# A change to a kernel

A Trainium2 kernel in raw Bass. Each change is traced through the code before it is run; then its result is given, and at the end why.

## The inputs

From the reference program:

~~~python
D_MODEL = 1024
BATCH = 1
SEQ = 512
DEPTH = 2
N_MIX_HEADS = 16
HEAD_DIM = D_MODEL // N_MIX_HEADS
N_HEADS_DIL = 6
DILATED_PAIRS = ((128, 1), (512, 4), (2048, 16))
N_HEADS_DIFF = 4
DIFF_QK_DIM = HEAD_DIM // 2
N_HEADS_SB = 6
D_MIX = (N_HEADS_DIL + N_HEADS_DIFF + N_HEADS_SB) * HEAD_DIM
IN_SIZES = (N_HEADS_DIL * HEAD_DIM,) * 3 + (N_HEADS_DIFF * 2 * DIFF_QK_DIM,) * 2 + (N_HEADS_DIFF * HEAD_DIM,) + (N_HEADS_SB * HEAD_DIM,) * 3
D_IN = sum(IN_SIZES)
D_FF = 2816
Q_BLOCK = 128
NORM_EPS = 1e-6
N_NORMS = 6
D_MIX_2 = D_MODEL
HG_WIDTH = D_MIX_2 // 2
HG_HEAD_DIM = 128
HG_HEADS = HG_WIDTH // HG_HEAD_DIM
HG_CHUNK = 64
NSA_WIDTH = D_MIX_2 - HG_WIDTH
NSA_HEAD_DIM = 64
NSA_HEADS = NSA_WIDTH // NSA_HEAD_DIM
NSA_KV_GROUPS = 2
NSA_HPG = NSA_HEADS // NSA_KV_GROUPS
CMP_BLOCK = 32
CMP_STRIDE = 16
CMP_HIDDEN = 128
SLC_BLOCK = 64
SLC_TOPK = 16
SLC_LOCAL = 2
WINDOW = 512
Q_BLOCK_2 = 64
N_BUCKETS = 32
MAX_DISTANCE = 128
ALPHA = (2.0 * DEPTH) ** 0.25
def setup_inputs(seed=0):
    out = dict(first_inputs(seed))
    for name, value in second_inputs(seed + 1).items():
        if name != "x":
            out[name + "_2"] = value
    return out
def setup_inputs(seed=0):
    import zlib
    import numpy as np
    out = dict(_drawn_inputs(seed))
    spreads = {}
    factors = {'diff_subln_gain': 3.321,
     'hg_lb_param_2': 4.544,
     'hg_norm_w_2': 8.0,
     'cmp_pos_k_2': 64.0,
     'cmp_pos_v_2': 47.011,
     'rel_bias_2': 8.0}
    for name, (base, spread) in spreads.items():
        noise = np.random.default_rng([zlib.crc32(name.encode()), seed]).standard_normal(out[name].shape)
        drawn = base * np.exp(spread * noise) if base else spread * noise
        out[name] = __import__('jax').numpy.asarray(drawn.astype(out[name].dtype))
    for name, factor in factors.items():
        out[name] = (out[name] * factor).astype(out[name].dtype)
    return out
~~~

## The kernel

This version passes the check below. Parts that the changes do not touch are left out, as marked.

~~~python
from contextlib import ExitStack
import math
import numpy as np
import concourse.bass as bass
from concourse import mybir
F32 = mybir.dt.float32
F32R = mybir.dt.float32r
BF16 = mybir.dt.bfloat16
ALU = mybir.AluOpType
ACT = mybir.ActivationFunctionType
AX_X = mybir.AxisListType.X
P = 128
# ... lines 13 to 50 left out
def build(nc, t):
    ctx = ExitStack()
    with ctx:
# ... lines 54 to 93 left out
        w_lo = sem("w_lo")
# ... lines 95 to 215 left out
        def landed(eng, n, i=0, per=0):
            eng.wait_ge(w_lo, i * per + (n + 1))
# ... lines 218 to 239 left out
        def load(eng, n, src, width, i=0, per=0):
            if per or n >= NSLOT:
                eng.wait_ge(w_lo, i * per + (n - NSLOT + 1))
# ... lines 243 to 270 left out
        def lo(eng, n, width=WIDE, i=0, per=0):
            if n >= total_slots[0] or per == 0 and n in by_vector:
                return
            if per == 0 and n - 1 in by_vector:
                eng.wait_ge(w_lo, n)
            eng.wait_ge(w_hi, i * per + (n + 1))
            h, l = parts_of(n, per)
            eng.tensor_tensor(l[:, 0:width], ring[:, n % NSLOT, 0:width], h[:, 0:width],
                              ALU.subtract).then_inc(w_lo, 1)
# ... lines 280 to 350 left out
        def vector_lo(eng, n):
            eng.wait_ge(w_hi, n + 1)
            eng.wait_ge(w_lo, n)
            h, l = parts_of(n)
            eng.tensor_tensor(l, ring[:, n % NSLOT, :], h, ALU.subtract).then_inc(w_lo, 1)
# ... lines 356 to 1179 left out
                eng.tensor_tensor(acc, bank[OUT_SQ[m % 2]][:, :], acc, ALU.add).then_inc(sq_used, 1)
            eng.wait_ge(early_out, KD)
            for m in range(KD):
                if m:
                    add(m - 1)
                eng.wait_ge(*tile_end(n_out + A1, B1, m, KD - 1))
                eng.tensor_tensor(yT[:, m, :], bank[4 + m % 2][:, :], early[:, m, :], ALU.add).then_inc(y_done, 1)
            eng.wait_ge(stat_ready, 4)
            eng.sem_inc(sq_used, 1)
        def pe_out(eng, n0, free, made, parts_h, parts_l):
            def col(m):
                free(eng, m)
                landed(eng, n0 + m)
                for kc in range(KD):
                    if m == 0 and made[kc]:
                        eng.wait_ge(*made[kc])
                    mm = product(eng, bank[4 + m % 2][:, :], n0 + m, kc * P, (kc + 1) * P,
                                 parts_h[kc], parts_l[kc], kc == 0, kc == KD - 1)
                mm.then_inc(slots_done, 1)
            for m in range(KD):
                col(m)
        found = {"slot_in0": 48, "slot_in1": 32, "w_hi": 4, "w_lo": 4, "slots_done": 3, "h_hi": KD, "h_ready": KD,
                 "xsq_ready": KD, "g_free": 2, "sq_used": 2, "y_done": 2}
        def start_layer(block):
            names = sorted(nsem, key=lambda name: nsem[name].num)
            cuts = [0] + [names.index([n for n in names if n in found][k]) for k in (3, 6, 9)] + [len(names)]
            def clear(eng, quarter):
                mine = names[cuts[quarter]:cuts[quarter + 1]]
                first = 0
                for k in range(1, len(mine) + 1):
                    if k == len(mine) or nsem[mine[k]].num != nsem[mine[k - 1]].num + 1:
                        eng.sem_clear(range(nsem[mine[first]].num, nsem[mine[k - 1]].num + 1))
                        first = k
                for name in mine:
                    if name in found:
                        eng.sem_inc(nsem[name], found[name])
            @block.sync
            def _(sp):
                clear(sp, 0)
            @block.scalar
            def _(act):
                clear(act, 1)
            @block.vector
            def _(dve):
                clear(dve, 2)
            @block.gpsimd
            def _(pool):
                clear(pool, 3)
        onehot, rb, rows8 = mix[0:33, 0:640], mix[0:33, 640:648], mix[0:8, 648:1288]
        def bias_table(first, count, step):
            return bass.AP(tensor=t["spread"].tensor, offset=first * 640 + P - 1,
                           ap=[[NSA * 640 - 1, P], [step * 640, count], [1, S]])
        spares.add(2)
        ahead.add(1)
        by_vector.update((0, 1))
        def pe_first(eng):
            def high(n, kc, v, first=False):
                return eng.matmul(bank[JOINT_BANKS[n]][:, :], parts_of(n)[0][:, kc * P:(kc + 1) * P], v[:, kc, :],
                                  start=first, stop=False, skip_group_check=True)
            def low(n, kc):
                return eng.matmul(bank[JOINT_BANKS[n]][:, :], parts_of(n)[1][:, kc * P:(kc + 1) * P], hH[:, kc, :],
                                  start=False, stop=(kc == KD - 1), skip_group_check=True)
            eng.wait_ge(w_hi, 1)
            for kc in range(KD + 1):
                if kc < KD:
                    eng.wait_ge(h_hi, kc + 1)
                    high(0, kc, hH, kc == 0)
                if kc:
                    if kc == 1:
                        landed(eng, 0)
                    eng.wait_ge(h_ready, kc)
                    high(0, kc - 1, hL)
                    mm = low(0, kc - 1)
            mm.then_inc(slots_done, 1)
            for n in (1, 2):
                eng.wait_ge(w_hi, n + 1)
                for kc in range(KD):
                    high(n, kc, hH, kc == 0)
                    high(n, kc, hL)
                landed(eng, n)
# ... lines 1260 to 1266 stand in the diff
                    if m < 2:
                        load(sp, m, t["first"][m, :, :], WIDE)
                    sp.dma_start(xT[:, 2 * m:2 * m + 2, :], t["xT"][:, 2 * m:2 * m + 2, :]).then_inc(x_in[m], 16)
                sp.wait_ge(c_done, 2)
                sp.dma_start(t["row"], rows8).then_inc(w_in1, 16)
                sp.dma_start(mats[:, :, :], t["mats"]).then_inc(par_in, 16)
                for n in range(2, 5):
                    load(sp, n, t["first"][n, :, :], WIDE)
                sp.wait_ge(w_in1, 16)
                sp.dma_start(t["spread"], t["row"].unsqueeze(0).broadcast_to([P, NSA, 640])).then_inc(bias_out, 16)
                slot_sem(sp, 4)
            @block.tensor
            def _(pe):
                pe.wait_ge(tab_in, 48)
                for n, c in enumerate((0, 320)):
                    pe.matmul(bank[4 + n][0:8, 0:320], rb, onehot[:, c:c + 320], start=True, stop=True).then_inc(c_out, 1)
                pe_first(pe)
            @block.scalar
            def _(act):
                act.dma_start(onehot, t["onehot"]).then_inc(tab_in, 16)
                act.dma_start(rb[0:32, :], t["rel_bias"]).then_inc(tab_in, 16)
                act.dma_start(rb[32:33, :], t["one8"]).then_inc(tab_in, 16)
                act.dma_start(gnext, t["gfirst"]).then_inc(x_in[0], 16)
                act.preload_act_table_set(EXP_LN)
                hi(act, 0)
                for m in range(KD):
                    if m == 2:
                        hi(act, 1)
                    act.wait_ge(x_in[m // 2], 16 if m // 2 else 32)
                    act.activation(hH[:, m, :], xT[:, m, :], ACT.Copy, scale=gnext[:, m:m + 1]).then_inc(h_hi, 1)
                hi(act, 2)
                for m in range(KD):
                    act.activation(yT[:, m, :], xT[:, m, :], ACT.Square).then_inc(xsq_ready, 1)
                hi(act, 3)
            @block.vector
            def _(dve):
                for n, c in enumerate((0, 320)):
                    dve.wait_ge(c_out, n + 1)
                    dve.tensor_copy(rows8[:, c:c + 320], bank[4 + n][0:8, 0:320]).then_inc(c_done, 1)
                dve.wait_ge(w_hi, 1)
                dve.tensor_tensor(parts_of(0)[1], ring[:, 0, :], parts_of(0)[0], ALU.subtract).then_inc(w_lo, 1)
                for m in range(KD):
                    rest(dve, 0, m, gnext)
                vector_lo(dve, 1)
                dve.wait_ge(par_in, 16)
                dve.tensor_copy(matsb[:, 0, :], ident)
                dve.tensor_copy(matsb[:, 1, :], mats[:, MASK, :])
                dve.tensor_copy(negR[:, 0, :], negL)
                dve.tensor_copy(negR[:, 1, :], negones)
# ... lines 1316 to 1323 stand in the diff
        n_ffn0, n_in = 0, FFN_SLOTS
        n_out = n_in + N_IN
        n_ffn1 = n_out + KD
        n_next = n_ffn1 + FFN_SLOTS
        total_slots[0] = n_next + 4
        spares.update((2, n_ffn1 + 2))
        by_vector.update((n_in - 1, n_in, n_in + 1, n_in + 2, n_in + 3, n_ffn1 + 2, n_ffn1 + 3, n_next + 2, n_next + 3))
        ahead.update((1, n_in, n_ffn1 + 1, n_next + 1))
        def place(v, k):
            return v[:, k:k + 2, :].rearrange("p c s -> p (c s)")
        placed.update({n_in + 1: (place(guL, 4), place(guL, 6), n_in - 2),
                       n_in + 2: (place(guH, 5), place(guH, 7), n_in - 1),
                       n_ffn1: (place(guH, 16), place(guH, 18), n_out + A1),
                       n_next: (place(guH, 0), place(guH, 2), n_next - 2),
                       n_next + 2: (place(guH, 4), place(guH, 6), n_next - 2)})
# ... lines 1339 to 1345 stand in the diff
                    sp.dma_start(small[:, 98:100], of_layer(layer, "subg")).then_inc(par_in, 16)
                    sp.dma_start(lam_in[:, 0:129], of_layer(layer, "lam")).then_inc(par_in, 16)
                    sp.dma_start(gnext, of_layer(layer, "gnext")).then_inc(par_in, 16)
                    stream(sp, layer, t["w8_1"], 5, A - 5, n_ffn0 + 5, WIDE)
                    stream_down(sp, layer, t["down_1"], 0, n_ffn0 + A)
                    stream(sp, layer, t["w8_1"], A, 4, n_in, WIDE)
                    sp.wait_ge(slots_done, n_in)
                    sp.dma_start(tab1, t["table1"]).then_inc(tab_in, 16)
                    stream(sp, layer, t["w8_1"], A + 4, N_IN + KD - 4, n_in + 4, WIDE)
                    stream(sp, layer, t["w8_1"], A + N_IN + KD, A, n_ffn1, WIDE)
                    stream_down(sp, layer, t["down_1"], B, n_ffn1 + A)
                    stream(sp, layer, t["next_1"], 0, 5, n_next, WIDE)
                    slot_sem(sp, n_next + 4)
                @block.tensor
                def _(pe):
                    pe_ffn(pe, 0, n_ffn0, 0, rms_free(0), stat=0, halves=0)
                    pe_proj_T(pe, n_in, 0, T_FIRST, T_IN, h0=8, stat=1)
                    pe_proj_N(pe, n_in + T_FIRST, V_BANKS[0], after={2: (ln_ready, 3), 3: (r_steps, 1)})
                    pe.wait_ge(tp_free, T_FIRST)
                    pe_proj_N(pe, n_in + T_FIRST + 4, V_BANKS[1], taken=(0, 1, 2, 3))
                    pe_soft(pe)
                    pe_stick(pe)
                    pe_out1(pe)
                    pe_stat_out(pe, 1, 1, 4, 7)
                    pe_ffn(pe, 1, n_ffn1, 16, rms_free(2), stat=2)
                    pe_stat_out(pe, 2, 0, 4, 3)
                    joint_of(pe, n_next, 24, JOINT_BANKS if layer < DEPTH - 1 else (0, 2, 7))
                @block.scalar
                def _(act):
                    act_ffn(act, 0, 0, n_ffn0, 0, halves=True)
                    act.wait_ge(par_in, 64)
                    act_leave_halves(act, n_in - 1, n_in, 0, 1, gcol[:, 16:24])
                    hi(act, n_in + 4)
                    act.wait_ge(stat_ready, 3)
                    act.activation(rlog, bank[3][:, 0:NT], ACT.Ln, bias=EPS_RMS).then_inc(r_steps, 1)
                    act_root(act, 2, EPS_RMS)
                    act.wait_ge(r_steps, 1)
                    act.activation(rcol, rlog, ACT.Exp, scale=-0.5).then_inc(r_steps, 1)
                    act_hi(act, n_in + 5, T_FIRST + 5)
                    act.wait_ge(seq, 4)
                    act.activation(lamtmp[:, 2:4], lamtmp[:, 0:2], ACT.Exp).then_inc(par_ready, 1)
                    act_soft(act)
                    act_stick(act)
                    act_out1(act)
                    act_root(act, 3, EPS_RMS)
                    act_split(act, 8, gcol[:, 32:40], n_ffn1 + 3)
                    act_ffn(act, 1, 2, n_ffn1, 4)
                    act_split(act, 16, gnext, n_next + 3)
                @block.vector
                def _(dve):
                    sum_x_squares(dve, 0)
                    dve.wait_ge(par_in, 64)
                    dve.tensor_scalar(ghalf, gcol, 0.5, None, ALU.mult).then_inc(seq, 1)
                    dve.tensor_tensor(lamprod, lam_in[:, 0:64].rearrange("p (a n) -> p a n", a=2),
                                      lam_in[:, 64:128].rearrange("p (a n) -> p a n", a=2), ALU.mult).then_inc(seq, 1)
                    dve.wait_ge(seq, 2)
                    dve.tensor_reduce(lamtmp[:, 0:2], lamprod, AX_X, ALU.add).then_inc(seq, 1)
                    dve.tensor_scalar(subg, subg, small[:, 99:100], None, ALU.mult).then_inc(seq, 1)
                    dve.wait_ge(seq, 4)
                    dve.wait_ge(rs_ready, 1)
                    dve_ffn(dve, 0, n_ffn0, True)
                    dve_ys(dve, 0, halves=True)
                    vector_lo(dve, n_in - 1)
                    vector_lo(dve, n_in)
                    dve_leave_halves(dve, n_in, 0, 1, ghalf[:, 8:16], 8, gcol[:, 16:24])
                    vector_lo(dve, n_in + 3)
                    sum_x_squares(dve, 1)
                    dve.wait_ge(rs_ready, 3)
                    for j in range(T_FIRST):
                        dve_proj_T(dve, j)
                    dve.wait_ge(r_steps, 2)
                    dve_proj_N(dve, n_in + T_FIRST, V_BANKS[0], V1[:, :, 0:512], scale=rcol)
                    dve_proj_N(dve, n_in + T_FIRST + 4, V_BANKS[1], V1[:, :, 512:1024], scale=rcol)
                    dve.wait_ge(par_ready, 1)
                    dve.tensor_tensor(lamtmp[:, 4:5], lamtmp[:, 3:4], lamtmp[:, 2:3], ALU.subtract).then_inc(seq, 1)
                    dve.wait_ge(seq, 5)
                    dve.tensor_scalar(negcol, lamtmp[:, 4:5], lam_in[:, 128:129], None, ALU.subtract).then_inc(seq, 1)
                    dve.wait_ge(seq, 6)
                    dve.wait_ge(tab_in, 16)
                    dve_soft(dve)
                    dve_stick(dve)
                    dve_out1(dve)
                    dve_post(dve, 3, 8, gcol[:, 24:32], n_ffn1 + 2, 16, gcol[:, 32:40])
                    sum_x_squares(dve, 2)
                    dve.wait_ge(rs_ready, 5)
                    dve_ffn(dve, 1, n_ffn1, True)
                    dve_ys(dve, 2)
                    dve_post(dve, 5, 16, ghalf[:, 40:48], n_next + 2, 24, gnext)
                @block.gpsimd
                def _(pool):
                    pool_ffn(pool, n_ffn0)
                    los(pool, n_in + 2, n_out + 2)
# ... lines 1438 to 1444 stand in the diff
        sc = Layout(mix, MW)
        sc.take(16 * S)
        forget_at = sc.at
        LF = sc.take(2048).rearrange("p (b n) -> p b n", b=NT)
        HV = sc.take(2048).rearrange("p (b n) -> p b n", b=NT)
        tab2 = mix[:, forget_at:forget_at + NSA * S].rearrange("p (h s) -> p h s", h=NSA)
        span_at = sc.at
        span = sc.take(1024)
        levels = sc.take(1024).bitcast(mybir.dt.int32)
        par = sc.take(64 + 128 + 1)
        posk, posv, w2k, w2v = par[:, 0:32], par[:, 32:64], par[:, 64:128], par[:, 128:192]
        gwcol = par[:, 192:193]
        g1, b1, g2, b2 = (small[:, 8 * n:8 * n + 8] for n in range(4))
        flags = sc.take(4)
        vg = sc.take(NT * VG).rearrange("p (b n) -> p b n", b=NT)
        gate = sc.take(NT * 24).rearrange("p (b n) -> p b n", b=NT)
        chid = sc.take(128).rearrange("p (k n) -> p k n", k=2)
        kcmp = sc.take(32)
        vcmp = sc.take(128)
        valid = sc.take(1)
        sc.at = -(-sc.at // 8) * 8
        both_at = sc.at
        winK = sc.take(32 * NCMP).rearrange("p (i n) -> p i n", i=16)
        winV = sc.take(32 * NCMP).rearrange("p (i n) -> p i n", i=16)
        w1k = yflat[:, 0:2048].rearrange("p (i n) -> p i n", i=16)
        w1v = yflat[:, 2048:4096].rearrange("p (i n) -> p i n", i=16)
        sc.at = both_at
        kN = sc.take(2048).rearrange("p (b n) -> p b n", b=NT)
        kT = sc.take(2048).rearrange("p (h s) -> p h s", h=HG)
        t_at = sc.at
        QR = sc.take(2 * LEVELS * P).rearrange("p (r l s) -> p r l s", r=2, l=LEVELS)
        KL = sc.take(1792).rearrange("p (r l s) -> p r l s", r=2, l=LEVELS)
        spanR = at("spanR", M + sc.at, [P, 1024], F32R)
        sc.take(1024)
        scs = sc.take(256).rearrange("p (r s) -> p r s", r=2)
        ST = sc.take(512).rearrange("p (r s) -> p r s", r=4)
        T1 = mix[:, t_at:t_at + 2048].rearrange("p (b n) -> p b n", b=NT)
        T2 = mix[:, t_at + 2048:t_at + 4096].rearrange("p (b n) -> p b n", b=NT)
        logA, logB = kT[:, 0, :], kT[:, 1, :]
        lbp0, lbp1 = T2[:, 2, :], T2[:, 3, :]
        E = yflat[:, 0:2048].rearrange("p (r n) -> p r n", r=2)
        QI = yflat[:, 3584:4096].rearrange("p (r s) -> p r s", r=4)
        KDE = yflat[:, 2048:3584].rearrange("p (b n) -> p b n", b=3)
        def wide(v):
            return v.unsqueeze(1).broadcast_to([P, NT, 512])
        def step(ins, count):
            ins.then_inc(count, 1)
        def dve_forget(eng):
            eng.wait_ge(slots_done, n_in2 + 3)
            step(eng.tensor_tensor(T1[:, 0, :], lbp1, lbp0, ALU.subtract), f_dve)
            dve_windows(eng, 1)
            eng.wait_ge(f_act, 3)
            step(eng.scalar_tensor_tensor(T1[:, 1, :], T1[:, 0, :], 0.0, T1[:, 1, :], ALU.max, ALU.add), f_dve)
            eng.wait_ge(f_dve, 2)
            step(eng.tensor_scalar(logB, T1[:, 1, :], flags[:, 1:2], None, ALU.mult), f_dve)
            step(eng.tensor_tensor(T1[:, 2, :], T1[:, 0, :], T1[:, 1, :], ALU.subtract), f_dve)
            eng.wait_ge(f_dve, 4)
            step(eng.tensor_scalar(logA, T1[:, 2, :], flags[:, 0:1], flags[:, 2:3], ALU.mult, ALU.add), f_dve)
            eng.wait_ge(f_dve, 5)
        def dve_forget_gates(eng):
            eng.wait_ge(f_act, 6)
            step(eng.scalar_tensor_tensor(T2, LF, 0.0, T1, ALU.min, ALU.subtract), f_dve)
            eng.wait_ge(f_dve, 6)
            step(eng.tensor_tensor(T2, T2, wide(logB), ALU.add), f_dve)
            eng.wait_ge(f_dve, 7)
            eng.wait_ge(c_hid, 1)
            step(eng.tensor_tensor(kN, T2, LF, ALU.subtract), f_dve)
            step(eng.tensor_tensor(T1, wide(logA), T2, ALU.subtract), f_dve)
            eng.wait_ge(f_dve, 9)
            step(eng.tensor_tensor(LF, wide(logA), T2, ALU.max), f_dve)
        def dve_forget_last(eng):
            eng.wait_ge(f_act, 10)
            eng.wait_ge(f_dve, 10)
            step(eng.tensor_tensor(LF, LF, T1, ALU.add), f_dve)
        def act_forget(eng, n):
            if n in (1, 2, 4, 5, 9):
                eng.wait_ge(f_act, n)
            if n == 0:
                eng.wait_ge(f_dve, 1)
                step(eng.activation(T1[:, 1, :], T1[:, 0, :], ACT.Abs), f_act)
# ... lines 1525 to 2219 left out
            eng.tensor_tensor(yT[:, KD - 1, :], bank[5][:, :], yT[:, KD - 1, :], ALU.add).then_inc(y_done, 1)
        norm_rs = bank[4][:, :]
        def pool_low(eng, q, h0):
            for m in range(KD):
                eng.wait_ge(h_hi, h0 + m + 1)
                eng.wait_ge(x_ready, 8 * q + m + 1)
                eng.tensor_tensor(hL[:, m, :], xT[:, m, :], hH[:, m, :], ALU.subtract).then_inc(h_ready, 1)
        mean = sq[:, 1, :]
        SUB_BY_POOL = range(4, KD)
        def pool_centre(eng):
            eng.wait_ge(mean_kept, 2)
            for m in SUB_BY_POOL:
                eng.tensor_tensor(yT[:, m, :], yT[:, m, :], mean, ALU.subtract).then_inc(centred, 1)
        def dve_ln(eng, q, g, last=False):
            def sub(m):
                if m == KD - 1:
                    eng.wait_ge(y_done, 8 * q + 8 + 2)
                eng.tensor_tensor(yT[:, m, :], yT[:, m, :], bank[6][:, :], ALU.subtract).then_inc(sub_ready, 1)
            def scale(m):
                if last and m in SUB_BY_POOL:
                    eng.wait_ge(centred, m - SUB_BY_POOL[0] + 1)
                else:
                    eng.wait_ge(sub_ready, 8 * q + m + 1)
                eng.scalar_tensor_tensor(yT[:, m, :], yT[:, m, :], g[:, m:m + 1], norm_rs,
                                         ALU.mult, ALU.mult).then_inc(t_ready, 1)
            eng.wait_ge(*((mean_kept, 2) if last else (e_sq, q + 1)))
            sub(0)
            eng.wait_ge(e_sq, q + 1)
            eng.wait_ge(v_ready, q + 1)
            eng.tensor_tensor(rs, bank[7][:, :], lnv, ALU.subtract).then_inc(var_ready, 1)
            sub(1)
            sub(2)
            eng.wait_ge(rs_ready, q + 1)
            scale(0)
            for m in range(KD):
                if m + 3 < (SUB_BY_POOL[0] if last else KD):
                    sub(m + 3)
                if m + 1 < KD:
                    scale(m + 1)
        def act_square(eng, q, m):
            if q == 0:
                eng.wait_ge(y_done, m + 3)
            else:
                eng.wait_ge(c_ready, CENTERED.index(m) + 1)
            if m >= 2:
                eng.wait_ge(c_sum, 7 * q + m - 1)
            eng.activation(bank[SQ_BANK[m % 2]][:, :], yT[:, m, :], ACT.Square).then_inc(c_sq, 1)
        def act_x_scaled(eng):
            eng.activation(yT[:, KD - 1, :], xT[:, KD - 1, :], ACT.Copy, scale=ALPHA).then_inc(x_scaled, 1)
        def act_ln(eng, q, b, third, last=False):
            eng.wait_ge(y_done, 8 * q + 8 + 2)
            eng.activation(sq[:, 0, :], yT[:, KD - 1, :], ACT.Square).then_inc(c_sq, 1)
            eng.wait_ge(e_ready, q + 1)
            if last:
                eng.activation(mean, bank[6][:, :], ACT.Copy).then_inc(mean_kept, 1)
                eng.wait_ge(mean_kept, 2)
            eng.activation(lnv, mean if last else bank[6][:, :], ACT.Square).then_inc(e_sq, 1)
            hi(eng, third)
            eng.wait_ge(var_ready, q + 1)
            eng.activation(lnv, rs, ACT.Ln, bias=EPS_LN).then_inc(ln_ready, 1)
            eng.wait_ge(ln_ready, q + 1)
            eng.activation(norm_rs, lnv, ACT.Exp, scale=-0.5).then_inc(rs_ready, 1)
            for m in range(KD):
                eng.wait_ge(t_ready, 8 * q + m + 1)
                if not last:
                    eng.activation(hH[:, m, :], yT[:, m, :], ACT.Identity, bias=b[:, m:m + 1]).then_inc(h_hi, 1)
                eng.activation(xT[:, m, :], yT[:, m, :], ACT.Identity, bias=b[:, m:m + 1]).then_inc(x_ready, 1)
        n_in2, n_vg = 0, 16
        n_out2 = 28
        n_ffn2 = n_out2 + KD
        n_next2 = n_ffn2 + FFN_SLOTS
        total_slots[0] = n_next2 + 4
        spares.clear()
        spares.update((2, n_ffn2 + 2, n_next2 + 2))
        placed.clear()
        by_vector.clear()
        ahead.clear()
        ahead.update((1, n_ffn2 + 1, n_next2 + 1))
        widths += [WIDE] * n_vg + [c * VG for c in VG_ROWS]
        for layer in range(DEPTH):
# ... lines 2300 to 2306 stand in the diff
                    sp.dma_start(par, of_layer(layer, "par2")).then_inc(par_in, 16)
                    sp.dma_start(small[:, 0:32], of_layer(layer, "ln2")).then_inc(par_in, 16)
                    sp.dma_start(flags, of_layer(layer, "flags")).then_inc(par_in, 16)
                    sp.dma_start(T2[:, 2:4, :], of_layer(layer, "lbp")).then_inc(par_in, 16)
                    sp.dma_start(valid, t["valid"]).then_inc(par_in, 16)
                    sp.dma_start(w1k, of_layer(layer, "w1k")).then_inc(w_in1, 16)
                    sp.dma_start(w1v, of_layer(layer, "w1v")).then_inc(w_in1, 16)
                    stream(sp, layer, t["w8_2"], 6, 2, n_in2 + 6, WIDE)
                    sp.dma_start(mix[:, span_at:span_at + 2048], t["table2"]).then_inc(span_in, 16)
                    stream(sp, layer, t["w8_2"], 8, 8, n_in2 + 8, WIDE)
                    for k, c in enumerate(VG_ROWS):
                        load(sp, n_vg + k, t["vg_2"][bass.ds(layer, 1), k, :, 0:c * VG].rearrange("a p n -> (a p) n"), c * VG)
                    stream(sp, layer, t["w8_2"], 16, 10, n_in2 + 20, WIDE)
                    sp.wait_ge(slots_done, n_out2)
                    sp.wait_ge(bias_out, 16)
                    sp.dma_start(early[:, 6:8, :], bias_table(0, 2, 4)).then_inc(tab_first, 16)
                    sp.wait_ge(ho_ready, HU)
                    for h in (1, 5):
                        sp.dma_start(tab2[:, h:h + 3, :], bias_table(h, 3, 1)).then_inc(tab_rest, 16)
                    stream(sp, layer, t["w8_2"], 26, KD - 2 + A, n_out2 + 2, WIDE)
                    stream_down(sp, layer, t["down_2"], 0, n_ffn2 + A)
                    if last:
                        for m in range(KD):
                            sp.wait_ge(x_ready, 8 + m + 1)
                            sp.dma_start(t["out"][:, m:m + 1, :], xT[:, m:m + 1, :]).then_inc(io, 16)
                        sp.wait_ge(io, 16 * KD)
                    else:
                        stream(sp, layer, t["next_2"], 0, 5, n_next2, WIDE)
                        slot_sem(sp, n_next2 + 4)
                @block.tensor
                def _(pe):
                    pe_proj_N(pe, n_in2 + 3, (1, 3, 4, 5))
                    pe_compress(pe)
                    pe_turn(pe, 3)
                    pe_compress_out(pe)
                    for j in range(4, T2_EARLY - 1):
                        pe_turn(pe, j)
                    pe.wait_ge(vp_free, 4)
                    pe_hgrn_turn(pe)
                    pe_turn(pe, T2_EARLY - 1)
                    pe_hgrn_suffix(pe)
                    pe.wait_ge(k_back, HG)
                    pe_proj_N(pe, n_in2 + 12, HV_BANKS)
                    pe.wait_ge(tp_free, T2_EARLY)
                    pe.wait_ge(suf_exp, 3)
                    pe_proj_N(pe, n_vg, VG_BANKS, VG, VG_ROWS, taken=(0, 0, 5, 6),
                              between={0: lambda eng: pe_decays(eng, 0), 1: lambda eng: pe_decays(eng, 1)})
                    pe_hgrn(pe)
                    pe_nsa(pe)
                    pe_out2(pe)
                    pe_layer_norm(pe, 0)
                    pe_ffn(pe, 0, n_ffn2, 8, ln_free(1), norm=1)
                    pe_layer_norm(pe, 1, not last)
                    if not last:
                        joint_of(pe, n_next2, 16, (0, 2, turn_bank(2)))
                @block.scalar
                def _(act):
                    hi(act, n_in2 + 4)
                    for j in range(3):
                        act_turn(act, j)
                    act.preload_act_table_set(EXP_LN)
                    hi(act, n_in2 + 5)
                    for n in range(3):
                        act_forget(act, n)
                    act_hi(act, n_in2 + 6, 3)
                    for n in range(3, 6):
                        act_forget(act, n)
                    act_compress(act)
                    act.preload_act_table_set(EXP_LN)
                    for j in range(3, T2_EARLY):
                        act_turn(act, j)
                        hi(act, n_in2 + T2_SLOT[j] + 2)
                        for n in FORGET_AT.get(j, ()):
                            act_forget(act, n)
                        if j == T2_EARLY - 2:
                            act_hgrn_turn(act)
                    act_hgrn_suffix(act)
                    act.wait_ge(tp_free, T2_EARLY)
                    for h in range(HG):
                        act.activation(projT[:, HGT + h, :], projT[:, HGT + h, :], ACT.Silu).then_inc(silu_g, 1)
                    act.preload_act_table_set(EXP_LN)
                    act_hi(act, n_in2 + 14, 5)
                    act_decayed(act, 0)
                    hi(act, n_in2 + 19, width(n_in2 + 19))
                    act_decayed(act, 1)
                    act_hi(act, n_in2 + 20, 2)
                    act.wait_ge(vp_free, 12)
                    act.activation(gate, vg[:, :, 256:280], ACT.Exp, scale=-1.0).then_inc(gate_ready, 1)
                    act_hgrn(act)
                    act_nsa(act)
                    hi(act, n_out2 + 5)
                    for m in range(KD - 1):
                        act_square(act, 0, m)
                        if m % 2:
                            hi(act, n_out2 + 6 + m // 2)
                        if m == KD - 3:
                            hi(act, n_ffn2 + 1)
                    act_ln(act, 0, b1, n_ffn2 + 2)
                    act_silu(act, 0, n_ffn2)
                    act_x_scaled(act)
                    act_down(act, n_ffn2 + A, lambda m, i, per: None, act_squares)
                    act_ln(act, 1, b2, n_next2 + 2, last)
                    hi(act, n_next2 + 3)
                @block.vector
                def _(dve):
                    dve.wait_ge(par_in, 80)
                    dve_windows(dve, 0)
                    dve_forget(dve)
                    dve_proj_N(dve, n_in2 + 3, (1, 3, 4, 5), LF)
                    dve_forget_gates(dve)
                    dve_compress(dve)
                    dve_forget_last(dve)
                    dve_hgrn_keys(dve)
                    dve_decay_parts(dve)
                    dve_proj_N(dve, n_in2 + 12, HV_BANKS, HV)
                    dve.memset(scs[:, :, :], 0.0).then_inc(c_zero, 1)
                    for u in range(2):
                        dve_queries(dve, u)
                    dve_proj_N(dve, n_vg, VG_BANKS, vg, VG, len(VG_ROWS))
                    dve.wait_ge(span_in, 16)
                    dve_hgrn(dve)
                    dve_nsa(dve)
                    for m in range(KD):
                        if m == KD - 1:
                            add_square(dve, 0, m - 1)
                        dve_out2(dve, m)
                        if 0 < m < KD - 1:
                            add_square(dve, 0, m - 1)
                    dve_ln(dve, 0, g1)
                    dve_ffn(dve, 0, n_ffn2, False)
                    dve_sum(dve, 1, n_ffn2 + A, 3, 0)
                    add_output(dve, 0)
                    with dve.Fori(0, 2) as i:
                        for m in (1, 2):
                            dve_sum(dve, 1, n_ffn2 + A, 3, m, i, 2)
                            add_output(dve, m, i, 2)
                    dve_sum(dve, 1, n_ffn2 + A, 3, SHIFT - 1)
                    add_output(dve, SHIFT - 1)
                    dve_shifted(dve, n_ffn2 + A)
                    dve_ln(dve, 1, g2, last)
                @block.gpsimd
                def _(pool):
                    los(pool, 4, n_in2 + 22)
                    pool_hgrn(pool)
                    los(pool, n_out2 + 2, n_ffn2 + 3)
                    pool_low(pool, 0, 8)
                    pool_ffn(pool, n_ffn2)
                    if last:
                        pool_centre(pool)
                    else:
# ... lines 2457 to 2464 stand in the diff
def constants():
    p = np.arange(P)[:, None]
    c = np.arange(S)[None, :]
    dist = p + (S - P) - c
    count = (dist <= 128).astype(np.int64) + (dist % 4 == 0) + (dist % 16 == 0)
    mult = np.where((dist >= 0) & (count > 0), count, 1)
    dil = [np.where((dist >= 0) & (count > 0), sl * dist - np.log(mult), BIG) for sl in alibi(DIL)]
    dif = [np.where(dist >= 0, sl * dist, BIG) for sl in alibi(DIFF)]
    table1 = np.stack(dil + dif, 1).reshape(P, -1).astype(np.float32)
    j, k = np.arange(P)[:, None], np.arange(P)[None, :]
    mats = np.zeros((7, P, P), np.float32)
    mats[0] = -1.0
    mats[1] = 1.0 / D
    mats[2] = (j // DH == k // DH) / DH
    mats[3] = -1.0 * (j >= k)
    mats[4] = np.eye(P)
    mats[5] = j > k
    mats[6] = np.where(j >= k, -BIG, 0.0)
    return table1, np.ascontiguousarray(mats.transpose(1, 0, 2))
def columns(w):
    k, n = w.shape
    return w.reshape(k // P, P, n // P, P).transpose(2, 1, 0, 3).reshape(n // P, P, k)
def rows(w, width, per):
    k, n = w.shape
    return w.reshape(k // P // per, per, P, width).transpose(0, 2, 1, 3).reshape(-1, P, per * width)
def parts(v, counts, w):
    out = np.zeros((len(counts), P, WIDE), v.dtype)
    k = 0
    for i, c in enumerate(counts):
        out[i, :, 0:c * w] = v[k:k + c].transpose(1, 0, 2).reshape(P, c * w)
        k += c
    return out
def down(w):
    return np.concatenate([parts(w[:, m * P:(m + 1) * P].reshape(KF, P, P), DOWN, P) for m in range(KD)])
def split_out(w, k):
    c = columns(w).reshape(KD, P, KD, P).transpose(0, 2, 1, 3)
    return np.concatenate([v.reshape(-1, 8, P, P).transpose(0, 2, 1, 3).reshape(-1, P, WIDE)
                           for v in (c[:, :k], c[:, k:])])
def gate_up(g, u):
    return np.stack([columns(g), columns(u)], 1).reshape(2 * KF, P, WIDE)
def by_partition(v):
    return v.reshape(-1, KD, P).transpose(2, 0, 1).reshape(P, -1)
def laid_out(x, norm_gains, w_ffn_gate, w_ffn_up, w_ffn_down, w_in, w_out, diff_lambda, diff_subln_gain, **second):
    a = {}
    a["xT"] = x[0].T.reshape(KD, P, S).transpose(1, 0, 2)
    a["table1"], a["mats"] = constants()
    w8, w11 = [], []
    for l in range(DEPTH):
        c = np.cumsum([0, 384, 384, 384, 256, 256, 256, 384, 384, 384])
        part = [w_in[l][:, c[i]:c[i + 1]] for i in range(9)]
        qk = np.concatenate([part[i] for i in (0, 1, 3, 4, 6, 7)], 1)
        v = np.concatenate([part[i] for i in (2, 5, 8)], 1)
        turns = columns(qk)[list(T_ORDER)]
        w8 += [gate_up(w_ffn_gate[l, 0], w_ffn_up[l, 0]), turns[:T_FIRST], rows(v[:, :512], 512, 2),
               rows(v[:, 512:], 512, 2), turns[T_FIRST:], split_out(w_out[l], 5), gate_up(w_ffn_gate[l, 1], w_ffn_up[l, 1])]
        w11 += [down(w_ffn_down[l, 0]), down(w_ffn_down[l, 1])]
    a["w8_1"] = np.concatenate(w8).reshape(DEPTH, -1, P, WIDE)
    a["down_1"] = np.concatenate(w11).reshape(DEPTH, -1, P, WIDE)
    a["gfirst"] = by_partition(norm_gains[0, 0])
    a["gnext"] = np.stack([by_partition(norm_gains[l, 0]) for l in range(1, DEPTH)] + [np.ones((P, KD), np.float32)])
    a["gains1"] = np.stack([by_partition(norm_gains[l]) for l in range(DEPTH)])
    init = [0.8 - 0.6 * math.exp(-0.3 * l) for l in range(DEPTH)]
    lam = diff_lambda[:, [0, 2, 1, 3], :].reshape(DEPTH, 1, 128)
    tail = np.array(init, np.float32).reshape(DEPTH, 1, 1)
    a["lam"] = np.broadcast_to(np.concatenate([lam, tail], 2), (DEPTH, P, 129))
    gain = np.concatenate([diff_subln_gain] * 2, 1)[:, :, None]
    keep = np.broadcast_to(np.array([1.0 - i for i in init], np.float32).reshape(DEPTH, 1, 1), (DEPTH, P, 1))
    a["subg"] = np.concatenate([gain, keep], 2)
    laid_out_2(a, **second)
    a["first"] = a["w8_1"][0, 0:5]
    a["next_1"] = np.stack([a["w8_1"][l, 0:5] for l in range(1, DEPTH)] + [a["w8_2"][0, 0:5]])
    a["next_2"] = np.stack([a["w8_2"][l, 0:5] for l in range(1, DEPTH)] + [a["w8_2"][0, 0:5]])
    return {k: np.ascontiguousarray(v) for k, v in a.items()}
def bucket(n):
    exact = 16
    nf = np.maximum(n, 1).astype(np.float32)
    large = exact + (np.log(nf / np.float32(exact)) / np.float32(math.log(128 / exact)) * np.float32(16)).astype(np.int32)
    return np.where(n < exact, np.maximum(n, 0), np.minimum(large, 31))
def constants_2():
    x = np.arange(640)
# ... lines 2545 to 2605 left out
~~~

## The check

Each version is built for the chip and then run in the instruction-level simulator with its race detector on. The run must end, and the outputs must be finite and agree with the reference within bounds. A version can fail by a data race, a semaphore race, a deadlock, NaN or inf, wrong values, a read of memory that it has not written, or a refusal by the build. The simulator fills memory that was never written with NaN and refuses most reads of bytes that still belong to an earlier tile.

## Change 1, to the kernel above

~~~diff
--- before.py
+++ after.py
@@ -1260,7 +1260,7 @@
                 for kc in range(KD):
                     mm = low(n, kc)
                 mm.then_inc(slots_done, 1)
-        with nc.Block() as block:
+        with nc.Block(no_gpsimd_drain=True) as block:
             @block.sync
             def _(sp):
                 for m in range(4):
@@ -1316,8 +1316,9 @@
             @block.gpsimd
             def _(pool):
                 los(pool, 2, 4)
+                pool.wait_ge(w_lo, 4)
         by_vector.clear()
-        with nc.Block() as block:
+        with nc.Block(no_gpsimd_drain=True) as block:
             start_layer(block)
         FFN_SLOTS = 2 * KF + 3 * KD
         A, B = 2 * KF, 3 * KD
@@ -1339,7 +1340,7 @@
         def of_layer(layer, name):
             return t[name][bass.ds(layer, 1), :, :].rearrange("a p n -> (a p) n")
         for layer in range(DEPTH):
-            with nc.Block() as block:
+            with nc.Block(no_gpsimd_drain=True) as block:
                 @block.sync
                 def _(sp):
                     sp.dma_start(small[:, 0:48], of_layer(layer, "gains1")).then_inc(par_in, 16)
@@ -1438,7 +1439,8 @@
                     pool_diff(pool)
                     los(pool, n_out + 2, n_ffn1 + 2)
                     pool_ffn(pool, n_ffn1)
-            with nc.Block() as block:
+                    pool.wait_ge(w_lo, n_next + 4)
+            with nc.Block(no_gpsimd_drain=True) as block:
                 start_layer(block)
         HQ, HGT, NQ, KCM, VCM, KSL, KWI = 0, 4, 8, 12, 13, 14, 15
         yflat = yT[:, :, :].rearrange("p c s -> p (c s)")
@@ -2300,7 +2302,7 @@
             last = layer == DEPTH - 1
             if last:
                 total_slots[0] = n_next2
-            with nc.Block() as block:
+            with nc.Block(no_gpsimd_drain=True) as block:
                 @block.sync
                 def _(sp):
                     stream(sp, layer, t["w8_2"], 5, 1, n_in2 + 5, WIDE)
@@ -2457,8 +2459,9 @@
                         lo(pool, n_next2 + 2)
                         pool_low(pool, 1, 16)
                         lo(pool, n_next2 + 3)
+                        pool.wait_ge(w_lo, n_next2 + 4)
             if not last:
-                with nc.Block() as block:
+                with nc.Block(no_gpsimd_drain=True) as block:
                     start_layer(block)
 def alibi(n):
     return 2.0 ** (-8.0 * np.arange(1, n + 1, dtype=np.float32) / np.float32(n))
~~~

### Trace

1. The diff, hunk by hunk.
- Line 1263: the opening block takes `no_gpsimd_drain=True`; it touches the block-end ordering of all GpSimd work.
- Line 1319: `pool.wait_ge(w_lo, 4)` is added after `los(pool, 2, 4)`; the first `start_layer` block takes the flag.
- Line 1343: the first-kind layer block takes the flag.
- Line 1442: `pool.wait_ge(w_lo, n_next + 4)` is added after `pool_ffn(pool, n_ffn1)`; the following `start_layer` block takes the flag.
- Line 2305: the second-kind layer block takes the flag, for both `last` and not `last`.
- Line 2462: `pool.wait_ge(w_lo, n_next2 + 4)` is added in the non-last branch; the following `start_layer` block takes the flag.
No buffer, bank, shape or index changes. The semaphores concerned are `w_lo`, `h_ready`, `centred`, and all that `clear` resets.

2. What goes with the removed drain. The Trainium skill, "PSUM — Partial Sum Buffer", states that a sequencer instruction waits only for earlier instructions to be dispatched, and that a drain waits for the engine to go idle. By its name the flag removes that wait for GpSimd at block end; the Trainium skill does not say what `no_gpsimd_drain` emits. The test for each block is then: is every GpSimd write and increment waited on before the next block's `sem_clear` and reads?

3. Opening block, the count. VectorE adds 1 to `w_lo` for slot 0 (`parts_of(0)[1]`), and `vector_lo(dve, 1)` adds 1 after `wait_ge(w_lo, 1)`. `by_vector` is {0, 1}. `lo(pool, 2)` sees `n - 1 in by_vector` and waits `w_lo >= 2`, then increments to 3; slot 3 increments to 4. The body of `los` is left out; `found["w_lo"] = 4` agrees with slots 0 to 3. Can 4 be reached? Slot 3 needs `w_hi >= 4`, given by `hi(act, 3)`, the last ScalarE line. It can, and 4 is the total, so only all four increments meet the wait.

4. Opening block, the next accesses. `clear` runs `sem_clear` over `w_lo` and then `sem_inc` by 4. Both GpSimd instructions of this block increment `w_lo`, and GpSimd's own queue waits for the final value before it reaches the block end. The slot-3 low part, read in the next block after `landed` passes on the preset 4, is complete at that point. `pool.wait_ge(w_lo, 4)` closes both the clear and the read.

5. The `start_layer` blocks. GpSimd runs only `clear(pool, 3)`: `sem_clear` and `sem_inc` on the last quarter of `names`. No GpSimd tensor instruction or DMA stands in this block, so no SBUF write is left for a drain to cover. Could a preset from quarter 3 land after a wait of the next block? The quarter begins at the tenth of the eleven `found` names, so two presets come from GpSimd. They are issued on its queue before the block end; whether the remaining barrier covers them is builder code that is left out, and no finding rests on it.

6. First-kind layer block, the count. `total_slots[0] = n_next + 4`, so slots 4 to `n_next + 3` each give one increment on top of the preset of 4: final `w_lo` is `n_next + 4`. With D_FF 2816, KF = 22 and KD = 8: `FFN_SLOTS` = 44 + 24 = 68. `N_IN` is left out, so the figure stays symbolic. Slots `n_next + 2` and `n_next + 3` are in `by_vector`, and `dve_post(dve, 5, 16, ..., n_next + 2, 24, gnext)` takes the first of them as argument. Its body is left out. The other post call passes `n_ffn1 + 2`, and `by_vector` holds `n_ffn1 + 2` and `n_ffn1 + 3` in the same pattern; `found` presets 4 finished slots for the next block. The count `n_next + 4` matches both constants.

7. Can that wait close a cycle? It is the last line of GpSimd's program. VectorE's increments for `n_next + 2` and `n_next + 3` need `w_hi` from `act_ffn(act, 1, 2, n_ffn1, 4)` and `act_split(act, 16, gnext, n_next + 3)`, and earlier `w_lo` values, none issued after the new wait. Nothing waits on GpSimd past that line except the block end, so no cycle forms.

8. Does it cover GpSimd's last work? `vector_lo` waits `w_lo >= n` before its increment, so value `n_next + 4` needs every slot's increment, GpSimd's included. Other GpSimd work (`pool_diff`, anything extra in `pool_ffn`) is left out. `pool_diff` is issued before `los(pool, n_out + 2, n_ffn1 + 2)`. The Trainium skill, "TensorE: Matmul & The Clock Gate", gives GpSimd as strict FIFO per Q7 core, so each core takes its share of `pool_diff` before the later `lo` instructions, whose completion the wait requires of all cores. That order covers it.

9. Second-kind block, layer 0. `by_vector` is cleared, so GpSimd makes all low parts from slot 4. `total_slots[0] = n_next2 + 4`, with `n_next2` = 28 + 8 + 68 = 104; the wait is for 108. The last lines are `lo(pool, 106)` giving 107, `pool_low(pool, 1, 16)`, and `lo(pool, 107)` giving 108 after `w_hi >= 108` from `hi(act, n_next2 + 3)`. The wait equals the final value.

10. Is `h_ready` settled before its clear? `pool_low(pool, 1, 16)` runs m = 0 to 7, writes `hL[:, m, :]` and takes `h_ready` from 16 to 24. These are issued before `lo(pool, 107)` on the same per-core FIFO. `joint_of(pe, n_next2, 16, ...)` receives 16 as its base and, like `pe_first`, multiplies by `hL`; its waits are left out. The printed order puts the waited instruction last on the queue, which is what covers the eight increments.

11. Second-kind block, last layer. `total_slots[0] = 104`, and no wait is added. The final GpSimd work is `pool_centre`: four subtracts on `yT[:, 4..7, :]`, each adding 1 to `centred`. `scale(m)` with `last` waits `centred >= m - 3`: 1 at m = 4, 4 at m = 7. ScalarE then waits `t_ready >= 8 + m + 1`, and SP waits `x_ready` and `io >= 128`. Each of the four GpSimd writes precedes the store of its own chunk of `out`, and `if not last` means no clear follows.

12. Weighing. Each new wait equals the final count of `w_lo` (4, `n_next + 4`, 108), stands last on its queue, and depends on nothing issued after it. No printed line shows a race or a cycle. The riskiest access is the `sem_clear` of `h_ready` and `w_lo` after layer 0 of the second kind, closed by `pool.wait_ge(w_lo, n_next2 + 4)` behind `lo(pool, n_next2 + 3)`. The remaining risk is a semaphore race reported at a clear, from lines left out. The forecast is that the version passes.

Verdict before the run: it passes the check (chance of passing: 77 in 100).

### Result

The version passed the check. It also gave the right result on a Trainium2 chip.

## Why change 1 passed

A near version failed with a semaphore race:

~~~text
SemaphoreRace: Activation (I-300) clears semaphore 103:w_lo from 4 to 0 but is not ordered after these increments of it, which may then land after it:
  Pool (I-271) (incremented it to 4)
~~~

From that version to this one:

~~~diff
--- before.py
+++ after.py
@@ -1317,4 +1317,5 @@
             def _(pool):
                 los(pool, 2, 4)
+                pool.wait_ge(w_lo, 4)
         by_vector.clear()
         with nc.Block(no_gpsimd_drain=True) as block:
@@ -1439,4 +1440,5 @@
                     los(pool, n_out + 2, n_ffn1 + 2)
                     pool_ffn(pool, n_ffn1)
+                    pool.wait_ge(w_lo, n_next + 4)
             with nc.Block(no_gpsimd_drain=True) as block:
                 start_layer(block)
@@ -2458,4 +2460,5 @@
                         pool_low(pool, 1, 16)
                         lo(pool, n_next2 + 3)
+                        pool.wait_ge(w_lo, n_next2 + 4)
             if not last:
                 with nc.Block(no_gpsimd_drain=True) as block:
~~~

The rule comes from the message: a `sem_clear` must be ordered after every earlier increment of that semaphore. With `no_gpsimd_drain=True` the block end no longer gives that order for GpSimd's instructions, so the weak place is the step from a block with GpSimd work into `start_layer`, whose `clear` resets `w_lo`.

The near version has the flag and lacks the waits. Its message names Activation (I-300) clearing `w_lo` from 4 to 0, unordered with Pool (I-271), which took it to 4. The value fits the opening block: VectorE gives 1 and 2 for slots 0 and 1, and `los(pool, 2, 4)` gives 3 and 4. I-271 is likely the subtract of `lo` for slot 3, and I-300 likely a `sem_clear` in `clear(act, 1)`. In the earlier kernel the GpSimd drain at block end protected these same lines.

`pool.wait_ge(w_lo, 4)` keeps it right: 4 is the total, so GpSimd's queue reaches the block end only after its last increment has landed. `pool.wait_ge(w_lo, n_next + 4)` and `pool.wait_ge(w_lo, n_next2 + 4)` (28 + 8 + 68 + 4 = 108) play the same part before the later clears; removing either alone is not run. An increment landing after the clear would leave `w_lo` off its preset of 4.

The trace in hindsight. Step 4 decided it, with the count of step 3: `pool.wait_ge(w_lo, 4)` orders GpSimd's last increment before the clear, the pair that the near version's message names. 

Steps 3, 6, 8 and 10 rested on left-out bodies (`los`, `dve_post`, `pool_ffn`, `pool_diff`, `joint_of`), steps 2 and 5 on unseen builder behaviour. The near version confirms step 2's reading of the flag. The pass settles, for the simulator, that `n_next + 4` and 108 are reached, that no race is reported on GpSimd's presets, and none at the clear of `h_ready`. It does not show whether queue order or TensorE's waits cover `h_ready`.

To carry over. When a block drops the GpSimd drain and the next block clears semaphores, list each semaphore that GpSimd increments and check that a wait for its final count, or for a later GpSimd compute instruction, or an explicit GpSimd drain, stands before the block end. Recount that final value so that the wait is both reachable and met only by the last increment.
